# A change to a kernel

A Trainium2 kernel in Tile. Each change is traced through the code before it is run; then its result is given, and at the end why.

## The inputs

From the reference program:

~~~python
D_MODEL = 2048
BATCH = 1
SEQ = 512
DEPTH = 1
HEAD_DIM = 128
N_HEADS = D_MODEL // HEAD_DIM
N_FOX_HEADS = N_HEADS // 2
N_NSA_HEADS = N_HEADS - N_FOX_HEADS
NSA_GROUP = 4
NSA_KV_HEADS = N_NSA_HEADS // NSA_GROUP
D_MIX = (N_FOX_HEADS + N_NSA_HEADS) * HEAD_DIM
CMP_BLOCK = 32
CMP_STRIDE = 16
SLC_BLOCK = 64
SLC_TOPK = 16
WINDOW = 512
Q_BLOCK = 128
D_FF = -(-8 * D_MODEL // (3 * 256)) * 256
RMS_EPS = 1e-6
NEG_INF = -1e30
FORCE_SCORE = 1e9
FOX_W = N_FOX_HEADS * HEAD_DIM
NSA_W = N_NSA_HEADS * HEAD_DIM
KV_W = NSA_KV_HEADS * HEAD_DIM
IN_SPLITS = (FOX_W, FOX_W, FOX_W, N_FOX_HEADS, NSA_W, KV_W, KV_W, KV_W, KV_W, KV_W, KV_W, 3 * N_NSA_HEADS)
IN_WIDTH = sum(IN_SPLITS)
kernel_name = "hybrid_fox_nsa_parallel_heads"
_drawn_inputs = setup_inputs
def setup_inputs(seed: int = 0) -> dict:
    key = jax.random.key(seed)
    ks = jax.random.split(key, 20)
    f32 = jnp.float32
    nrm = lambda k, shape, s: jax.random.normal(k, shape, f32) * s
    gain = lambda k, shape: 1.0 + 0.02 * jax.random.normal(k, shape, f32)
    L = DEPTH
    return {
        "x": nrm(ks[0], (BATCH, SEQ, D_MODEL), 1.0),
        "attn_norm": gain(ks[1], (L, D_MODEL)),
        "w_in": nrm(ks[2], (L, D_MODEL, IN_WIDTH), D_MODEL ** -0.5),
        "fox_forget_bias": 3.0 + 0.5 * jax.random.normal(ks[3], (L, N_FOX_HEADS), f32),
        "fox_q_norm": gain(ks[4], (L, HEAD_DIM)),
        "fox_k_norm": gain(ks[5], (L, HEAD_DIM)),
        "nsa_q_norm": gain(ks[6], (L, HEAD_DIM)),
        "cmp_k_norm": gain(ks[7], (L, HEAD_DIM)),
        "slc_k_norm": gain(ks[8], (L, HEAD_DIM)),
        "win_k_norm": gain(ks[9], (L, HEAD_DIM)),
        "cmp_pos_k": nrm(ks[10], (L, CMP_BLOCK, HEAD_DIM), 0.02),
        "cmp_pos_v": nrm(ks[11], (L, CMP_BLOCK, HEAD_DIM), 0.02),
        "cmp_w_k": nrm(ks[12], (L, CMP_BLOCK, HEAD_DIM, HEAD_DIM), (CMP_BLOCK * HEAD_DIM) ** -0.5),
        "cmp_w_v": nrm(ks[13], (L, CMP_BLOCK, HEAD_DIM, HEAD_DIM), (CMP_BLOCK * HEAD_DIM) ** -0.5),
        "w_out": nrm(ks[14], (L, D_MIX, D_MODEL), D_MIX ** -0.5),
        "ffn_norm": gain(ks[15], (L, D_MODEL)),
        "w_gate": nrm(ks[16], (L, D_MODEL, D_FF), D_MODEL ** -0.5),
        "w_up": nrm(ks[17], (L, D_MODEL, D_FF), D_MODEL ** -0.5),
        "w_down": nrm(ks[18], (L, D_FF, D_MODEL), D_FF ** -0.5),
    }
def setup_inputs(seed=0):
    import zlib
    import numpy as np
    out = dict(_drawn_inputs(seed))
    spreads = {}
    factors = {'attn_norm': 4.775,
     'fox_q_norm': 8.0,
     'fox_k_norm': 8.0,
     'nsa_q_norm': 8.0,
     'cmp_k_norm': 8.0,
     'slc_k_norm': 8.0,
     'win_k_norm': 8.0,
     'cmp_pos_k': 31.684,
     'cmp_pos_v': 25.34,
     'ffn_norm': 3.953}
    for name, (base, spread) in spreads.items():
        noise = np.random.default_rng([zlib.crc32(name.encode()), seed]).standard_normal(out[name].shape)
        drawn = base * np.exp(spread * noise) if base else spread * noise
        out[name] = __import__('jax').numpy.asarray(drawn.astype(out[name].dtype))
    for name, factor in factors.items():
        out[name] = (out[name] * factor).astype(out[name].dtype)
    return out
~~~

## The kernel

This version passes the check below.

~~~python
from contextlib import ExitStack
import concourse.bass as bass
import concourse.tile as tile
from concourse import mybir
from concourse._compat import with_exitstack
from concourse.masks import make_identity
F32 = mybir.dt.float32
FR = mybir.dt.float32r
AF = mybir.ActivationFunctionType
OP = mybir.AluOpType
AX = mybir.AxisListType
PSUM = bass.MemoryType.PSUM
P = 128
D = 2048
T = 512
NK = D // P
HD = 128
NH = 8
NB = T // P
DFF = 5632
NF = DFF // P
NJ = NF // 2
NG = 4
HALF = 8
SCALE = HD ** -0.5
EPS = 1e-6
BIG = 1e30
FAR = 1e33
V_FQ, V_FK, V_NQ, V_CK, V_SK, V_WK = range(6)
V_AN = 6
V_FN = V_AN + NK
V_PK = V_FN + NK
V_PV = V_PK + 32
V_N = V_PV + 32
POFF = (0, 128, 384, 768)
TOFF = (0, 512, 1024, 896)
PROD = ((1, 2, 0, 0), (6, 1, 1, 0), (0, 0, 2, 0), (5, 5, 0, 1), (3, 4, 1, 1), (4, 3, 2, 1), (2, 6, 3, 0))
FORM = 2 * 7 * 256
@with_exitstack
def hybrid_layer(ctx: ExitStack, tc: tile.TileContext, xT, vec, ffb, wfg, wfirst, win, cmpw, wout, wgu, wdn, out):
    nc = tc.nc
    pers = ctx.enter_context(tc.tile_pool(name="pers", bufs=1))
    att = ctx.enter_context(ExitStack())
    wst_ = ctx.enter_context(ExitStack())
    wpl = wst_.enter_context(tc.tile_pool(name="wpl", bufs=1, side="right"))
    oxp = att.enter_context(tc.tile_pool(name="oxp", bufs=1))
    ap_ = att.enter_context(tc.tile_pool(name="att", bufs=1))
    ps = ctx.enter_context(tc.tile_pool(name="ps", bufs=1, space=PSUM))
    nc.scalar.preload_act_table_set("natural_log_exp_and_others")
    bigm = pers.tile([P, 16 * 2 * T], FR, name="bigm")
    def big(i):
        return bigm[:, i * 2 * T:(i + 1) * 2 * T].rearrange("p (s t) -> p s t", s=2)
    def ftile(name):
        return pers.tile([P, T], F32, tag="f", name=name, bufs=4)
    def split(dst, src, scale=None, neg=None):
        if scale is None:
            nc.scalar.activation(dst[:, 0], src, AF.Copy)
            nc.vector.tensor_tensor(dst[:, 1], src, dst[:, 0].bitcast(F32), op=OP.subtract)
        else:
            nc.scalar.activation(dst[:, 0], src, AF.Copy, scale=scale)
            nc.vector.scalar_tensor_tensor(dst[:, 1], src, scale, dst[:, 0].bitcast(F32),
                                           op0=OP.mult, op1=OP.subtract)
    def load_w(src, name):
        n = src.shape[-1]
        st = wpl.tile([P, HALF * P], F32, tag="ws", name=f"ws_{name}", bufs=3)
        nc.sync.dma_start(st[:, :n], src)
        wp = wpl.tile([P, 2, HALF * P], FR, tag="wp", name=f"wp_{name}", bufs=2)
        split(wp[:, :, :n], st[:, :n])
        return wp
    def mm3(o, lh, ll, rh, rl, start, stop):
        nc.tensor.matmul(o, lh, rh, start=start, stop=False)
        nc.tensor.matmul(o, lh, rl, start=False, stop=False)
        nc.tensor.matmul(o, ll, rh, start=False, stop=stop)
    def run(steps):
        for _ in steps:
            pass
    def weave(main, side, n, m, d=0, r=0):
        done = 0
        for i, _ in enumerate(main):
            while done * (n - d) < (i + 1 - d) * (m - r) and next(side, side) is not side:
                done += 1
        run(side)
    def gemm_steps(o, srcs, mov, name):
        k = 0
        for j, src in enumerate(srcs):
            wp = load_w(src, f"{name}_{j}")
            for kk in range(src.shape[-1] // P):
                s = slice(kk * P, (kk + 1) * P)
                mm3(o, wp[:, 0, s], wp[:, 1, s], mov[k][:, 0, :], mov[k][:, 1, :],
                    k == 0, k == len(mov) - 1)
                k += 1
                yield
        assert k == len(mov)
    def gemm(*args):
        run(gemm_steps(*args))
    vt = pers.tile([P, V_N], F32, name="vt")
    nc.scalar.dma_start(vt, vec)
    def v1(i):
        return vt[:, i:i + 1]
    ident = pers.tile([P, P], F32, name="ident")
    make_identity(nc, ident)
    onesf = ftile("onesf")[:, :P]
    nc.vector.memset(onesf, 1.0)
    ones = pers.tile([P, P], FR, name="ones")
    nc.vector.tensor_copy(ones, onesf)
    identr = ap_.tile([P, NH], FR, name="identr")
    nc.vector.tensor_copy(identr, ident[:, :NH])
    def rsqrt(dst, src, n, tmp):
        nc.scalar.activation(dst, src, AF.Ln, scale=1.0 / n, bias=EPS)
        nc.scalar.activation(dst, dst, AF.Exp, scale=-0.5)
        nc.scalar.activation(tmp, dst, AF.Square)
        nc.vector.scalar_tensor_tensor(tmp, src, n * EPS, tmp, op0=OP.add, op1=OP.mult)
        nc.vector.tensor_scalar(tmp, tmp, -0.5 / n, 1.5, op0=OP.mult, op1=OP.add)
        nc.vector.tensor_tensor(dst, dst, tmp, op=OP.mult)
    def colsum(o, src, fr):
        split(fr, src)
        nc.tensor.matmul(o, ones, fr[:, 0], start=True, stop=False)
        nc.tensor.matmul(o, ones, fr[:, 1], start=False, stop=True)
    xg = []
    acc = pers.tile([P, T], F32, name="acc")
    rstd = pers.tile([P, T], F32, name="rstd")
    def row_rstd(name):
        fr = big(15) if name == "r2" else ap_.tile([P, 2, T], FR, tag="fr", name=f"fr_{name}")
        o = ps.tile([P, T], F32, tag="m", name=f"ps_{name}")
        colsum(o, acc, fr)
        rsqrt(rstd, o, float(D), ftile(f"tmp_{name}"))
    E = ap_.tile([P, T], F32, tag="ck", name="E")
    nc.gpsimd.iota(E, pattern=[[-1, T]], base=384, channel_multiplier=1, allow_small_or_imprecise_dtypes=True)
    nc.gpsimd.affine_select(E, E, pattern=[[-1, T]], compare_op=OP.is_ge, fill=FAR, base=384, channel_multiplier=1)
    dc = ap_.tile([P, NB, 32], F32, name="dc")
    nc.gpsimd.iota(dc, pattern=[[P, NB], [-16, 32]], base=-31, channel_multiplier=1, allow_small_or_imprecise_dtypes=True)
    mc = ap_.tile([P, NB, 32], F32, name="mc")
    nc.vector.tensor_scalar(mc, dc, 0.0, None, op0=OP.is_ge)
    nc.gpsimd.affine_select(dc, dc, pattern=[[P, NB], [-16, 32]], compare_op=OP.is_ge, fill=FAR, base=-31, channel_multiplier=1)
    pc = []
    for g in range(2):
        t = ap_.tile([P, NB, 64], F32, name=f"pc{g}")
        nc.vector.memset(t, 0.0)
        pc.append(t)
    gneg = ap_.tile([P, 2], F32, name="gneg")
    nc.vector.tensor_scalar_mul(gneg[:, 0:1], v1(V_FQ), -SCALE)
    nc.vector.tensor_scalar_mul(gneg[:, 1:2], v1(V_NQ), -SCALE)
    nproj = [0]
    def scaled(z, name, early=False):
        t = oxp.tile([P, T], F32, tag="ox", name=f"t_{name}", bufs=16) if early else ftile(f"t_{name}")
        nc.vector.tensor_tensor(t, z, rstd, op=OP.mult)
        return t
    def proj(name):
        z = ps.tile([P, T], F32, tag="g", name=f"ps_{name}", bufs=2)
        i = nproj[0]
        nproj[0] += 1
        yield from gemm_steps(z, [win[i, 0], win[i, 1]], xg, name)
        return scaled(z, name)
    live = {}
    def normed(name, gain, tag, bufs):
        t = yield from proj(name)
        sq = ftile(f"sq_{name}")
        nc.scalar.activation(sq, t, AF.Square)
        yield
        fr = ap_.tile([P, 2, T], FR, tag="fr", name=f"fr_{name}")
        o = ps.tile([P, T], F32, tag="m", name=f"ss_{name}")
        colsum(o, sq, fr)
        yield
        y = ftile(f"y_{name}")
        rsqrt(y, o, float(HD), ftile(f"tmp_{name}"))
        nc.vector.scalar_tensor_tensor(t, t, gain, y, op0=OP.mult, op1=OP.mult)
        r = ap_.tile([P, 2, T], FR, tag=tag, name=name, bufs=bufs)
        split(r, t)
        live[name] = r
    def value(name):
        t = yield from proj(name)
        yield
        o = ps.tile([P, T], F32, tag="t", name=f"vT_{name}", bufs=2)
        for i in range(NB):
            nc.tensor.transpose(o[:, i * P:(i + 1) * P], t[:, i * P:(i + 1) * P], ident)
        r = ap_.tile([P, 2, T], FR, tag="kv", name=name, bufs=5)
        split(r, o)
        live[name] = r
    class Branch:
        def __init__(self, name, q, k, v, nbs, gcol):
            self.name, self.q, self.k, self.v, self.nbs, self.gcol = name, q, k, v, nbs, gcol
        def scores(self):
            name, q, k = self.name, self.q, self.k
            self.p = p = ap_.tile([P, 1280], F32, tag="p", name=f"p_{name}", bufs=2)
            st = ap_.tile([P, 3, NB], F32, tag="st", name=f"st_{name}", bufs=4)
            for i in reversed(range(NB)):
                n = P * (i + 1)
                s = ps.tile([P, T], F32, tag="s", name=f"s_{name}{i}", bufs=2)
                qs = slice(i * P, n)
                mm3(s[:, :n], q[:, 0, qs], q[:, 1, qs], k[:, 0, :n], k[:, 1, :n], True, True)
                pi = p[:, POFF[i]:POFF[i] + n]
                nc.vector.tensor_tensor_reduce(pi, s[:, :n], self.nbs(i), 1.0, 3e38, OP.add, OP.min, st[:, 0, i:i + 1])
                nc.scalar.activation(pi, pi, AF.Exp, scale=-1.0, bias=st[:, 0, i:i + 1], accum_out=st[:, 1, i:i + 1])
                yield
            nc.vector.tensor_scalar_max(st[:, 2], st[:, 1], 1e-30)
            nc.vector.reciprocal(st[:, 2], st[:, 2])
            if self.gcol is not None:
                nc.vector.tensor_tensor(st[:, 2], st[:, 2], gate[:, :, self.gcol], op=OP.mult)
            for i in reversed(range(NB)):
                pi = p[:, POFF[i]:POFF[i] + P * (i + 1)]
                nc.vector.tensor_scalar_mul(pi, pi, st[:, 2, i:i + 1])
        def transposes(self):
            name, p = self.name, self.p
            self.pt = pt = ap_.tile([P, 2, 1280], FR, tag="pt", name=f"pt_{name}")
            for js in ((0,), (1, 3), (2,)):
                b = ps.tile([P, T], F32, tag="t", name=f"pT_{name}{js[0]}", bufs=2)
                o0 = TOFF[js[0]]
                w = 0
                for j in js:
                    for i in range(j, NB):
                        c = TOFF[j] - o0 + (i - j) * P
                        nc.tensor.transpose(b[:, c:c + P], p[:, POFF[i] + j * P:POFF[i] + (j + 1) * P], ident)
                        w += P
                split(pt[:, :, o0:o0 + w], b[:, :w])
                yield
        def pv(self, o, start, stop):
            v, pt = self.v, self.pt
            for n, j in enumerate((0, 1, 3, 2)):
                c = slice(TOFF[j], TOFF[j] + T - j * P)
                vs = slice(j * P, (j + 1) * P)
                mm3(o[:, j * P:], v[:, 0, vs], v[:, 1, vs], pt[:, 0, c], pt[:, 1, c],
                    start and n == 0, stop and n == NB - 1)
                yield
    oT = {}
    def keep(h, o):
        oT[h] = oxp.tile([P, T], F32, tag="ox", name=f"o{h}", bufs=16)
        nc.scalar.activation(oT[h], o, AF.Copy)
    def windows(which, pos):
        for half in range(2):
            if half == 0:
                xb = [ap_.tile([P, 2, T], FR, tag="q", name=f"xb_{which}{hl}", bufs=2) for hl in range(2)]
                xb = [b.rearrange("p g t -> p (g t)") for b in xb]
            else:
                xb = ap_.tile([P, 2, 1280], FR, tag="pt", name=f"xb_{which}")
                xb = [xb[:, hl, :2 * T] for hl in range(2)]
            for g in range(2):
                c = slice(g * T, (g + 1) * T)
                tmp = ftile(f"xt_{which}{half}{g}")
                pv = vt[:, None, pos + 16 * half:pos + 16 * half + 16].to_broadcast([P, 32, 16])
                nc.vector.tensor_tensor(tmp.rearrange("p (n l) -> p n l", l=16),
                                        tokens[which][g].rearrange("p (n l) -> p n l", l=16), pv, op=OP.add)
                nc.scalar.activation(xb[0][:, c], tmp, AF.Copy)
                nc.vector.tensor_tensor(xb[1][:, c], tmp, xb[0][:, c].bitcast(F32), op=OP.subtract)
                yield
            live[which, half] = xb
    def compress(which):
        z = ps.tile([P, 2, P], F32, tag="m", name=f"z_{which}")
        wi = 0 if which == "kc" else 4
        for b in range(8):
            st = oxp.tile([P, T], F32, tag="ox", name=f"ws_{which}{b}", bufs=16)
            nc.sync.dma_start(st, cmpw[wi + b // 2, :, b % 2 * T:(b % 2 + 1) * T])
            wp = ap_.tile([P, 2, T], FR, tag="kv", name=f"wp_{which}{b}", bufs=5)
            split(wp, st)
            for jj in range(4):
                l = 4 * b + jj
                xh, xl = live[which, l // 16]
                m = 64 if l < 16 else 63
                ws = slice(jj * P, (jj + 1) * P)
                at = bass.ds(l, m, step=16)
                nc.tensor.matmul(z[:m], xh[:, at], wp[:, :, ws], start=(l == 0), stop=False)
                nc.tensor.matmul(z[:m, 0], xl[:, at], wp[:, 0, ws], start=False, stop=(l == 31))
                yield
        r = ftile(f"zs_{which}")[:64, :P]
        nc.scalar.activation(r, z[:64, 0], AF.Copy)
        nc.vector.tensor_tensor(r, r, z[:64, 1], op=OP.add)
        if which == "kc":
            zks = ftile("zks")[:64, :P]
            ss = ap_.tile([64, 4], F32, name="ss")
            nc.scalar.activation(zks, r, AF.Square, accum_out=ss[:, 0:1])
            rsqrt(ss[:, 1:2], ss[:, 0:1], float(HD), ss[:, 2:3])
            nc.vector.tensor_scalar_mul(zks, r, ss[:, 1:2])
            yield
            zkT = ps.tile([P, 64], F32, tag="t", name="zkT", bufs=2)
            nc.tensor.transpose(zkT, zks, ident[:64, :64])
            split(Kc, zkT, v1(V_CK))
        else:
            split(Vc, r)
    def compressed(h, q, o):
        g = h // 4
        slope = 2.0 ** -(h + 1)
        s = ps.tile([P, NB, 64], F32, tag="m", name=f"sc{h}")
        gs = slice(32 * g, 32 * g + 32)
        for i in range(NB):
            qs = slice(i * P, (i + 1) * P)
            nc.tensor.matmul(s[:, i, :], q[:, 0, qs], Kc[:, :, gs], start=True, stop=False)
            nc.tensor.matmul(s[:, i, 32:64], q[:, 1, qs], Kc[:, 0, gs], start=False, stop=True)
        t = ap_.tile([P, NB, 32], F32, tag="ct", name=f"ct{h}", bufs=2)
        st = ap_.tile([P, 3, NB], F32, tag="st", name=f"stc{h}", bufs=4)
        nc.vector.scalar_tensor_tensor(t, dc, slope, s[:, :, 0:32], op0=OP.mult, op1=OP.add)
        nc.vector.tensor_tensor(t, t, s[:, :, 32:64], op=OP.add)
        nc.vector.tensor_reduce(st[:, 0], t, axis=AX.X, op=OP.min)
        nc.vector.tensor_tensor(t, t, st[:, 0, :, None].to_broadcast([P, NB, 32]), op=OP.subtract)
        nc.scalar.activation(t, t, AF.Exp, scale=-1.0)
        nc.vector.tensor_tensor(t, t, mc, op=OP.mult)
        nc.vector.tensor_reduce(st[:, 1], t, axis=AX.X, op=OP.add)
        nc.vector.tensor_scalar_max(st[:, 2], st[:, 1], 1e-30)
        nc.vector.reciprocal(st[:, 2], st[:, 2])
        nc.vector.tensor_tensor(st[:, 2], st[:, 2], gate[:, :, 3 * h], op=OP.mult)
        nc.vector.tensor_tensor(pc[g][:, :, gs], t, st[:, 2, :, None].to_broadcast([P, NB, 32]), op=OP.mult)
        yield
        b = ps.tile([P, T], F32, tag="t", name=f"pcT{h}", bufs=2)
        for i in range(NB):
            nc.tensor.transpose(b[:64, i * P:(i + 1) * P], pc[g][:, i, :], ident)
        pt = ap_.tile([P, 2, T], FR, tag="fr", name=f"ptc{h}")
        split(pt[:64], b[:64])
        yield
        mm3(o, Vc[:, 0], Vc[:, 1], pt[:64, 0], pt[:64, 1], False, False)
        yield
    gate = ap_.tile([P, NB, 24], F32, name="gate")
    cumr = ap_.tile([P, 2, T], FR, name="cumr")
    ncq = ap_.tile([P, NB, NH], F32, name="ncq")
    Kc = ap_.tile([P, 2, 64], FR, name="Kc")
    Vc = ap_.tile([64, 2, P], FR, name="Vc")
    tokens = {}
    def gates():
        tp = ps.tile([P, NB, 64], F32, tag="t", name="ps_fgT", bufs=2)
        for i in range(NB):
            nc.tensor.transpose(tp[:, i, :], tokens["fg"][:64, i * P:(i + 1) * P], ident[:64, :64])
        yield
        tf = ftile("tf")[:, :NB * 32].rearrange("p (i c) -> p i c", c=32)
        nc.scalar.activation(tf, tp[:, :, :32], AF.Copy)
        nc.vector.tensor_tensor(tf, tf, tp[:, :, 32:], op=OP.add)
        bf = ap_.tile([P, NH], F32, name="bf")
        nc.sync.dma_start(bf, bass.AP(tensor=ffb.tensor, offset=ffb.offset, ap=[[0, P], [1, NH]]))
        nc.scalar.activation(gate, tf[:, :, 8:32], AF.Exp, scale=-1.0)
        nc.vector.tensor_scalar_add(gate, gate, 1.0)
        nc.vector.reciprocal(gate, gate)
        lf = ap_.tile([P, 3, NB, NH], F32, name="lf")
        nc.vector.tensor_tensor(lf[:, 0], tf[:, :, 0:8], bf[:, None, :].to_broadcast([P, NB, NH]), op=OP.add)
        nc.vector.scalar_tensor_tensor(lf[:, 1], lf[:, 0], -1.0, lf[:, 0], op0=OP.mult, op1=OP.min)
        nc.scalar.activation(lf[:, 1], lf[:, 1], AF.Exp)
        nc.scalar.activation(lf[:, 1], lf[:, 1], AF.Ln, bias=1.0)
        nc.vector.scalar_tensor_tensor(lf[:, 2], lf[:, 0], 0.0, lf[:, 1], op0=OP.min, op1=OP.subtract)
        lfr = ap_.tile([P, 2, NB, NH], FR, name="lfr")
        split(lfr, lf[:, 2])
        tri = ap_.tile([P, T], FR, tag="fr", name="tri")
        trif = ftile("trif")
        nc.vector.memset(trif, 1.0)
        nc.gpsimd.affine_select(trif, trif, pattern=[[1, T]], compare_op=OP.is_ge, fill=0.0, base=0, channel_multiplier=-1)
        nc.vector.tensor_copy(tri, trif)
        yield
        cu = ps.tile([P, T], F32, tag="m", name="ps_cum")
        for j in range(NB):
            for hl in range(2):
                nc.tensor.matmul(cu[:NH, j * P:], lfr[:, hl, j, :], tri[:, :T - j * P],
                                 start=(j == 0 and hl == 0), stop=(j == NB - 1 and hl == 1))
        yield
        cum = ftile("cum")
        nc.vector.tensor_copy(cum[:NH], cu[:NH])
        split(cumr[:NH], cum[:NH])
        yield
        tq = ps.tile([P, NB, NH], F32, tag="t", name="ps_cq", bufs=2)
        for i in range(NB):
            nc.tensor.transpose(tq[:, i, :], cum[:NH, i * P:(i + 1) * P], ident[:NH, :NH])
        nc.vector.tensor_scalar_mul(ncq, tq, -1.0)
    def nsa(h):
        g = h // 4
        q = live.pop(f"qn{h}")
        nb = ap_.tile([P, T], F32, tag="nb", name=f"nb{h}", bufs=2)
        nc.gpsimd.tensor_scalar(nb, E, 2.0 ** -(h + 1), 0.0, op0=OP.mult, op1=OP.add)
        o = ps.tile([P, T], F32, tag="o", name=f"on{h}")
        s, w = [Branch(f"{b}{h}", q, live[f"k{m}{g}"], live[f"v{m}{g}"],
                       lambda i: nb[:, T - P * (i + 1):], 3 * h + c)
                for b, m, c in (("s", "s", 1), ("w", "w", 2))]
        c = compressed(h, q, o)
        yield from s.scores()
        yield from w.scores()
        next(c)
        yield
        yield from s.transposes()
        next(c)
        yield
        yield from s.pv(o, True, False)
        yield from c
        yield from w.transposes()
        yield from w.pv(o, False, True)
        keep(NH + h, o)
    def fox(h):
        q, k, v = [live.pop(f"{m}f{h}") for m in "qkv"]
        b = ps.tile([P, T], F32, tag="m", name=f"ck{h}")
        for hl in range(2):
            nc.tensor.matmul(b, identr[:NH, h:h + 1].to_broadcast([NH, P]), cumr[:NH, hl],
                             start=(hl == 0), stop=(hl == 1))
        ck = ap_.tile([P, T], F32, tag="ck", name=f"ckb{h}")
        nc.scalar.activation(ck, b, AF.Copy)
        yield
        o = ps.tile([P, T], F32, tag="o", name=f"of{h}")
        def nbs(i):
            n = P * (i + 1)
            nb = ap_.tile([P, T], F32, tag="nb", name=f"nbf{h}{i}", bufs=2)
            nc.gpsimd.tensor_scalar(nb[:, :n], ck[:, :n], ncq[:, i, h:h + 1], 1.0, op0=OP.add, op1=OP.mult)
            nc.gpsimd.affine_select(nb[:, n - P:n], nb[:, n - P:n], pattern=[[-1, P]], compare_op=OP.is_ge,
                                    fill=BIG, base=0, channel_multiplier=1)
            return nb[:, :n]
        f = Branch(f"f{h}", q, k, v, nbs, None)
        yield from f.scores()
        yield from f.transposes()
        yield from f.pv(o, True, True)
        keep(h, o)
    def chain(*gens):
        for g in gens:
            yield from g
    def nsa_q(h):
        return normed(f"qn{h}", gneg[:, 1:2], "q", 2)
    def fox_qkv(h):
        yield from normed(f"qf{h}", gneg[:, 0:1], "q", 2)
        yield from normed(f"kf{h}", v1(V_FK), "kv", 5)
        yield from value(f"vf{h}")
    first = [ps.tile([P, T], F32, tag=tag, name=f"ps_first{i}", bufs=n)
             for i, (tag, n) in enumerate((("s", 2), ("s", 2), ("t", 2), ("t", 2), ("o", 1)))]
    for k in range(NK):
        xs = oxp.tile([P, T], F32, tag="ox", name=f"x_{k}", bufs=16)
        nc.sync.dma_start(xs, xT[k])
        ws = oxp.tile([P, T], F32, tag="ox", name=f"w0_{k}", bufs=16)
        nc.sync.dma_start(ws, wfirst[k])
        t = big(k)
        split(t, xs, v1(V_AN + k))
        wp = wpl.tile([P, 2, HALF * P], FR, tag="wp", name=f"w0p_{k}", bufs=2)
        split(wp[:, :, :T], ws)
        if k == 0:
            wst = wpl.tile([P, HALF * P], F32, tag="ws", name="ws_fg", bufs=3)[:, :NK * 32]
            nc.sync.dma_start(wst, wfg)
            wst = wst.rearrange("p (k c) -> p k c", c=32)
            wf = wpl.tile([P, NK, 2, 32], FR, tag="wp", name="wf", bufs=2)
            nc.scalar.activation(wf[:, :, 0], wst, AF.Copy)
            nc.vector.tensor_tensor(wf[:, :, 1], wst, wf[:, :, 0].bitcast(F32), op=OP.subtract)
        for j in range(4):
            c = slice(j * P, (j + 1) * P)
            mm3(first[j], wp[:, 0, c], wp[:, 1, c], t[:, 0], t[:, 1], k == 0, k == NK - 1)
        for hl in range(2):
            nc.tensor.matmul(first[4][:64], wf[:, k], t[:, hl], start=(k == 0 and hl == 0),
                             stop=(k == NK - 1 and hl == 1))
        if k == 0:
            nc.scalar.activation(acc, xs, AF.Square)
        else:
            sq = ftile(f"sq{k}")
            nc.scalar.activation(sq, xs, AF.Square)
            nc.vector.tensor_tensor(acc, acc, sq, op=OP.add)
        xg.append(t)
    ks0 = normed("ks0", v1(V_SK), "kv", 5)
    next(ks0)
    row_rstd("r1")
    def unload():
        for j, which in enumerate(("kc", "vc")):
            tokens[which] = []
            for g in range(2):
                tokens[which].append(scaled(first[2 * j + g], f"{which}{g}", True))
                yield
        fg = oxp.tile([P, T], F32, tag="ox", name="fg", bufs=16)
        nc.vector.tensor_tensor(fg[:64], first[4][:64], rstd[:64], op=OP.mult)
        tokens["fg"] = fg
        yield
    N, NS, F, FS = 18, 26, 53, 12
    weave(ks0, unload(), N, 5, 9)
    weave(value("vs0"), windows("kc", V_PK), N - 1, 4, 4)
    weave(normed("kw0", v1(V_WK), "kv", 5), chain(compress("kc"), windows("vc", V_PV)), N, 37)
    weave(value("vw0"), compress("vc"), N - 1, 32)
    weave(nsa_q(0), gates(), N, 4, 2)
    for h in range(3):
        weave(nsa_q(h + 1), nsa(h), N, NS, 7, 17)
    weave(normed("ks1", v1(V_SK), "kv", 5), nsa(3), N, NS, 7, 17)
    run(value("vs1"))
    run(normed("kw1", v1(V_WK), "kv", 5))
    run(value("vw1"))
    run(nsa_q(4))
    for h in range(4, 7):
        weave(nsa_q(h + 1), nsa(h), N, NS, 7, 17)
    weave(chain(normed("qf0", gneg[:, 0:1], "q", 2), normed("kf0", v1(V_FK), "kv", 5)), nsa(7), 2 * N, NS, 6)
    run(value("vf0"))
    for h in range(NH - 1):
        weave(fox_qkv(h + 1), fox(h), F, FS, 4, 0)
    last = fox(NH - 1)
    order = list(range(NH, 2 * NH)) + list(range(NH))
    om = []
    for i, h in enumerate(order[:-1]):
        t = big(i)
        split(t, oT[h])
        om.append(t)
    run(last)
    t = big(NK - 1)
    split(t, oT[NH - 1])
    om.append(t)
    att.close()
    ffp = ctx.enter_context(tc.tile_pool(name="ffp", bufs=1, reuse_waits="tile"))
    dr = ctx.enter_context(tc.tile_pool(name="dr", bufs=1, space=bass.MemoryType.DRAM))
    x1d = [dr.tile([P, T], F32, name=f"x1d{n}") for n in range(NK)]
    ad = [dr.tile([P, 2, T], F32, name=f"ad{j}") for j in range(NJ)]
    formm = ffp.tile([P, 6 * FORM], FR, name="formm")
    def cut(m, at, n):
        return m[:, at:at + n]
    where = [(formm, i * FORM) for i in range(6)] + [(bigm, 0), (bigm, 3 * FORM)]
    forms = [cut(m, at, FORM).rearrange("p (s f t) -> p s f t", s=2, f=7) for m, at in where]
    def make_forms(pair, raw):
        nc.vector.tensor_tensor(raw[:, 3:5], raw[:, 7:8].to_broadcast([P, 2, 256]), raw[:, 0:3:2], op=OP.subtract)
        nc.vector.tensor_tensor(raw[:, 5], raw[:, 4], raw[:, 0], op=OP.subtract)
        nc.vector.tensor_tensor(raw[:, 6], raw[:, 5], raw[:, 1], op=OP.add)
        split(forms[pair].rearrange("p s f t -> p s (f t)"), raw[:, 0:7].rearrange("p f t -> p (f t)"))
    for m in range(NK):
        pair, second = m // 2, m % 2
        n = pair + HALF * second
        z = ps.tile([P, T], F32, tag="g", name=f"po{n}", bufs=2)
        steps = gemm_steps(z, [wout[n, 0], wout[n, 1]], om, f"o{n}")
        if m == NK - 1:
            for _ in range(4):
                next(steps)
            make_forms(HALF - 2, late)
        run(steps)
        xr = ftile(f"xr{n}")
        nc.sync.dma_start(xr, xT[n])
        t = ftile(f"x1_{n}")
        nc.vector.tensor_tensor(t, z, xr, op=OP.add)
        nc.scalar.dma_start(x1d[n], t)
        if not second:
            raw = ffp.tile([P, 8, 256], F32, tag="r", name=f"raw{pair}", bufs=2)
        nc.scalar.activation(raw[:, 1:3] if second else raw[:, 0:8:7], t.rearrange("p (h t) -> p h t", h=2), AF.Copy,
                             scale=v1(V_FN + n))
        sq = xr
        nc.scalar.activation(sq, t, AF.Square)
        if m == 0:
            nc.vector.tensor_copy(acc, sq)
        else:
            nc.vector.tensor_tensor(acc, acc, sq, op=OP.add)
        if second:
            if pair == HALF - 2:
                late = raw
            else:
                make_forms(pair, raw)
    cnt = [0, 0]
    wst_.close()
    fpl = ctx.enter_context(tc.tile_pool(name="fpl", bufs=1, side="right", reuse_waits="tile"))
    def hl_tile():
        cnt[1] += 1
        return cut(bigm, FORM * (2 - cnt[1] % 2), FORM)
    def group(src):
        i = cnt[0]
        cnt[0] += 1
        pool, tag, bufs = (ffp, "r", 2) if i % 3 else (fpl, "r0", 1)
        r = pool.tile([P, 8, 256], F32, tag=tag, name=f"r{i}", bufs=bufs)
        w = hl_tile().rearrange("p (s f c) -> p s f c", s=2, f=7)
        nc.sync.dma_start(r[:, 0:4].rearrange("p f c -> p (f c)"), src)
        nc.vector.tensor_tensor(r[:, 4:6], r[:, 1:3], r[:, 0:1].to_broadcast([P, 2, 256]), op=OP.add)
        nc.vector.tensor_tensor(r[:, 6], r[:, 4], r[:, 2], op=OP.add)
        nc.vector.tensor_tensor(r[:, 7], r[:, 6], r[:, 3], op=OP.add)
        split(w.rearrange("p s f c -> p s (f c)"), r[:, 1:8].rearrange("p f c -> p (f c)"))
        return w
    def evict(q, name):
        c = fpl.tile([P, 2, T], F32, tag="c", name=f"c_{name}", bufs=4)
        live[name] = c
        e = ftile(f"e_{name}")
        s1, v = e[:, 0:256], e[:, 256:512]
        u = c[:, 0, 256:512]
        nc.scalar.activation(s1, q[2][:, 0:256], AF.Copy)
        nc.vector.tensor_tensor(c[:, 0].rearrange("p (h t) -> p h t", h=2), q[0].rearrange("p (h t) -> p h t", h=2),
                                s1[:, None, :].to_broadcast([P, 2, 256]), op=OP.add)
        yield
        nc.vector.tensor_tensor(v, q[2][:, 256:512], u, op=OP.subtract)
        nc.vector.tensor_tensor(c[:, 1].rearrange("p (h t) -> p h t", h=2), q[1].rearrange("p (h t) -> p h t", h=2),
                                v[:, None, :].to_broadcast([P, 2, 256]), op=OP.add)
        yield
        nc.vector.tensor_tensor(u, u, q[1][:, 256:512], op=OP.subtract)
        nc.vector.tensor_tensor(u, q[3][:, 0:256], u, op=OP.add)
    def gate_out(j, q):
        if j == 0:
            row_rstd("r2")
        yield from evict(q, f"g{j}")
        g = live[f"g{j}"]
        nc.vector.tensor_tensor(g, g, rstd[:, None, :].to_broadcast([P, 2, T]), op=OP.mult)
        nc.scalar.activation(g, g, AF.Silu)
        yield
    def up_out(j, q):
        yield from evict(q, f"u{j}")
        g, u = live.pop(f"g{j}"), live.pop(f"u{j}")
        nc.vector.tensor_tensor(u, u, g, op=OP.mult)
        nc.scalar.dma_start(ad[j], u)
        yield
    SETS = (("s", "s", "t", "t"), ("g", "g", "o", "m"))
    BUFS = {"s": 2, "t": 2, "g": 2, "o": 1, "m": 1}
    pending = iter(())
    for j in range(NJ):
        for which in range(2):
            if j == 0 and which == 1:
                next(pending)
            q = [ps.tile([P, T], F32, tag=tag, name=f"q{which}{j}_{i}", bufs=BUFS[tag])
                 for i, tag in enumerate(SETS[which])]
            for g in range(NG):
                w = group(wgu[which, j, g])
                for kk in range(2):
                    k = 2 * g + kk
                    a = forms[k]
                    cs = slice(kk * P, (kk + 1) * P)
                    for fa, fb, b, h in PROD:
                        o = q[b][:, h * 256:(h + 1) * 256]
                        for n, (wp, xp) in enumerate(((0, 0), (0, 1), (1, 0))):
                            nc.tensor.matmul(o, w[:, wp, fb, cs], a[:, xp, fa], start=(k == 0 and h == 0 and n == 0),
                                             stop=(k == HALF - 1 and n == 2), skip_group_check=True)
                next(pending, None)
            run(pending)
            pending = (up_out if which else gate_out)(j, q)
    def wdown(p, k):
        st = fpl.tile([P, HALF * P], F32, tag="c", name=f"wd{p}_{k}", bufs=4)
        wp = hl_tile()[:, :2 * HALF * P].rearrange("p (s c) -> p s c", s=2)
        nc.sync.dma_start(st, wdn[p, k])
        split(wp, st)
        return wp
    def adown(p, k):
        if k % 2 == 0:
            live["a"] = ffp.tile([P, 2, T], F32, tag="r", name=f"a{p}_{k}", bufs=2)
            nc.sync.dma_start(live["a"], ad[k // 2])
        t = cut(formm, (p * NF + k) % 21 * 2 * T, 2 * T).rearrange("p (s t) -> p s t", s=2)
        split(t, live["a"][:, k % 2])
        return t
    for p in range(2):
        z = [ps.tile([P, T], F32, tag=tag, name=f"pd{p}{i}", bufs=BUFS[tag])
             for i, tag in enumerate(SETS[0] + SETS[1])]
        for k in range(0, NF, 2):
            wa = []
            for kk in (k, k + 1):
                wp = wdown(p, kk)
                wa.append((kk, wp, adown(p, kk)))
                if kk == 0 and p == 0:
                    next(pending)
            order = [(x, n) for h in range(2) for x in wa for n in range(4 * h, 4 * h + 4)]
            if 0 < k < NF - 2:
                order = [(x, n) for x in wa for n in range(HALF)]
            for (kk, wp, a), n in order:
                c = slice(n * P, (n + 1) * P)
                mm3(z[n], wp[:, 0, c], wp[:, 1, c], a[:, 0], a[:, 1], kk == 0, kk == NF - 1)
            run(pending)
        for n in range(HALF):
            m = p * HALF + n
            xr = ftile(f"x1r{m}")
            nc.sync.dma_start(xr, x1d[m])
            y = ftile(f"y{m}")
            nc.vector.tensor_tensor(y, z[n], rstd, op=OP.mult)
            nc.vector.tensor_tensor(y, y, xr, op=OP.add)
            nc.sync.dma_start(out[m], y)
def _tiles(w, np):
    k, n = w.shape
    w = w.reshape(2, k // (2 * P), P, n // P, P)
    return np.ascontiguousarray(w.transpose(3, 0, 2, 1, 4)).reshape(n // P, 2, P, -1)
def _blocks(w, np):
    w = w.reshape(2, NG, 2, P, -1, 2, P)
    w = np.stack([w[0, ..., 1, :], w[0, ..., 0, :], w[1, ..., 1, :], w[1, ..., 0, :]])
    return np.ascontiguousarray(w.transpose(4, 1, 3, 0, 2, 5)).reshape(-1, NG, P, 4 * 2 * P)
def kernel(x, attn_norm, w_in, fox_forget_bias, fox_q_norm, fox_k_norm, nsa_q_norm, cmp_k_norm, slc_k_norm,
           win_k_norm, cmp_pos_k, cmp_pos_v, cmp_w_k, cmp_w_v, w_out, ffn_norm, w_gate, w_up, w_down):
    import numpy as np
    import concourse.bacc as bacc
    from concourse.bass_utils import run_bass_kernel_spmd
    def f(a):
        return np.asarray(a)[0]
    wi = f(w_in)
    cut = {}
    at = 0
    for name, width in (("qf", 1024), ("kf", 1024), ("vf", 1024), ("ff", 8), ("qn", 1024), ("kc", 256), ("vc", 256),
                        ("ks", 256), ("vs", 256), ("kw", 256), ("vw", 256), ("gt", 24)):
        cut[name] = at
        at += width
    names = []
    for g in range(2):
        names += [(m, g) for m in ("ks", "vs", "kw", "vw")] + [("qn", 4 * g + r) for r in range(4)]
    for h in range(NH):
        names += [("qf", h), ("kf", h), ("vf", h)]
    cols = [wi[:, cut[m] + P * i:cut[m] + P * (i + 1)] for m, i in names]
    fg = np.concatenate([wi[:, cut["ff"]:cut["ff"] + 8], wi[:, cut["gt"]:cut["gt"] + 24]], axis=1)
    vec = np.concatenate(
        [np.stack([f(a) for a in (fox_q_norm, fox_k_norm, nsa_q_norm, cmp_k_norm, slc_k_norm, win_k_norm)], axis=1),
         f(attn_norm).reshape(NK, P).T, f(ffn_norm).reshape(NK, P).T, f(cmp_pos_k).T, f(cmp_pos_v).T], axis=1)
    wo = f(w_out).reshape(2, NH * P, D)[::-1].reshape(D, D)
    cw = [f(w).reshape(4, 8, P, P).transpose(0, 2, 1, 3).reshape(4, P, 8 * P) for w in (cmp_w_k, cmp_w_v)]
    wd = f(w_down).reshape(NF, P, 2, HALF * P).transpose(2, 0, 1, 3)
    arrays = {
        "xT": f(x).T.reshape(NK, P, T),
        "vec": vec,
        "ffb": f(fox_forget_bias),
        "wfg": fg.reshape(NK, P, 32).transpose(1, 0, 2).reshape(P, NK * 32),
        "wfirst": wi[:, cut["kc"]:cut["kc"] + 4 * P].reshape(NK, P, 4 * P),
        "win": _tiles(np.concatenate(cols, axis=1), np),
        "cmpw": np.concatenate(cw, axis=0),
        "wout": _tiles(wo, np),
        "wgu": np.stack([_blocks(f(w_gate), np), _blocks(f(w_up), np)]),
        "wdn": wd,
    }
    arrays = {n: np.ascontiguousarray(a) for n, a in arrays.items()}
    nc = bacc.Bacc("TRN2", target_bir_lowering=False, num_devices=1)
    args = [nc.dram_tensor(n, a.shape, mybir.dt.from_np(a.dtype), kind="ExternalInput").ap()
            for n, a in arrays.items()]
    args.append(nc.dram_tensor("out", (NK, P, T), F32, kind="ExternalOutput").ap())
    with tile.TileContext(nc) as tc:
        hybrid_layer(tc, *args)
    r = run_bass_kernel_spmd(nc, [arrays], core_ids=[0])
    y = r.results[0]["out"]
    return np.ascontiguousarray(y.reshape(D, T).T)[None]
~~~

## The check

Each version is built for the chip and then run in the instruction-level simulator with its race detector on. The run must end, and the outputs must be finite and agree with the reference within bounds. A version can fail by a data race, a semaphore race, a deadlock, NaN or inf, wrong values, a read of memory that it has not written, or a refusal by the build. The simulator fills memory that was never written with NaN and refuses most reads of bytes that still belong to an earlier tile. Tile gives a tile its slot at its first write; tiles of one tag take their slots in the order in which the code first writes them, while other ready work may be reordered; a deadlock over slots is found when the kernel is built. The race detector takes semaphore waits and drains, with what follows from them, as order. Queue order serves between TensorE's matmuls and transposes, except in the row-tile case below; on another engine it does not order a compute instruction's write after an earlier compute instruction's read, whatever the distance. It also counts as data races, when nothing orders them, two engines on one PSUM bank and 32-partition quadrant, reads included; two matmuls from different row tiles of one tiling mode into one bank and quadrant; and two Pool instructions in which different Q7 cores both read or both write the same 16 partitions, the cores being counted from each operand's start partition. A wait on an engine's compute instruction covers its earlier compute instructions. Most reads of SBUF or PSUM bytes last written under another tensor's name are refused, padding included.

## Change 1, to the kernel above

~~~diff
--- before.py
+++ after.py
@@ -41,12 +41,14 @@
     nc = tc.nc
     pers = ctx.enter_context(tc.tile_pool(name="pers", bufs=1))
     att = ctx.enter_context(ExitStack())
+    ctx.enter_context(tc.tile_pool(name="pad", bufs=1, side="right")).tile([P, 16], F32, name="pad")
     wst_ = ctx.enter_context(ExitStack())
     wpl = wst_.enter_context(tc.tile_pool(name="wpl", bufs=1, side="right"))
     oxp = att.enter_context(tc.tile_pool(name="oxp", bufs=1))
     ap_ = att.enter_context(tc.tile_pool(name="att", bufs=1))
     ps = ctx.enter_context(tc.tile_pool(name="ps", bufs=1, space=PSUM))
     nc.scalar.preload_act_table_set("natural_log_exp_and_others")
+    vt = pers.tile([P, V_N], F32, name="vt")
     bigm = pers.tile([P, 16 * 2 * T], FR, name="bigm")
     def big(i):
         return bigm[:, i * 2 * T:(i + 1) * 2 * T].rearrange("p (s t) -> p s t", s=2)
@@ -93,7 +95,6 @@
         assert k == len(mov)
     def gemm(*args):
         run(gemm_steps(*args))
-    vt = pers.tile([P, V_N], F32, name="vt")
     nc.scalar.dma_start(vt, vec)
     def v1(i):
         return vt[:, i:i + 1]
@@ -528,15 +529,15 @@
     cnt = [0, 0]
     wst_.close()
     fpl = ctx.enter_context(tc.tile_pool(name="fpl", bufs=1, side="right", reuse_waits="tile"))
-    def hl_tile():
-        cnt[1] += 1
-        return cut(bigm, FORM * (2 - cnt[1] % 2), FORM)
+    def ctile(name):
+        return fpl.tile([P, 2, T], F32, tag="c", name=name, bufs=4)
+    spare = [ctile(f"c_{i}") for i in range(4)]
     def group(src):
         i = cnt[0]
         cnt[0] += 1
         pool, tag, bufs = (ffp, "r", 2) if i % 3 else (fpl, "r0", 1)
         r = pool.tile([P, 8, 256], F32, tag=tag, name=f"r{i}", bufs=bufs)
-        w = hl_tile().rearrange("p (s f c) -> p s f c", s=2, f=7)
+        w = cut(bigm, FORM * (1 + i % 2), FORM).rearrange("p (s f c) -> p s f c", s=2, f=7)
         nc.sync.dma_start(r[:, 0:4].rearrange("p f c -> p (f c)"), src)
         nc.vector.tensor_tensor(r[:, 4:6], r[:, 1:3], r[:, 0:1].to_broadcast([P, 2, 256]), op=OP.add)
         nc.vector.tensor_tensor(r[:, 6], r[:, 4], r[:, 2], op=OP.add)
@@ -544,7 +545,7 @@
         split(w.rearrange("p s f c -> p s (f c)"), r[:, 1:8].rearrange("p f c -> p (f c)"))
         return w
     def evict(q, name):
-        c = fpl.tile([P, 2, T], F32, tag="c", name=f"c_{name}", bufs=4)
+        c = spare.pop() if spare else ctile(f"c_{name}")
         live[name] = c
         e = ftile(f"e_{name}")
         s1, v = e[:, 0:256], e[:, 256:512]
@@ -561,6 +562,7 @@
         nc.vector.tensor_tensor(u, q[3][:, 0:256], u, op=OP.add)
     def gate_out(j, q):
         if j == 0:
+            yield
             row_rstd("r2")
         yield from evict(q, f"g{j}")
         g = live[f"g{j}"]
@@ -573,13 +575,11 @@
         nc.vector.tensor_tensor(u, u, g, op=OP.mult)
         nc.scalar.dma_start(ad[j], u)
         yield
-    SETS = (("s", "s", "t", "t"), ("g", "g", "o", "m"))
+    SETS = (("s", "s", "t", "o"), ("g", "g", "m", "t"))
     BUFS = {"s": 2, "t": 2, "g": 2, "o": 1, "m": 1}
     pending = iter(())
     for j in range(NJ):
         for which in range(2):
-            if j == 0 and which == 1:
-                next(pending)
             q = [ps.tile([P, T], F32, tag=tag, name=f"q{which}{j}_{i}", bufs=BUFS[tag])
                  for i, tag in enumerate(SETS[which])]
             for g in range(NG):
@@ -598,7 +598,7 @@
             pending = (up_out if which else gate_out)(j, q)
     def wdown(p, k):
         st = fpl.tile([P, HALF * P], F32, tag="c", name=f"wd{p}_{k}", bufs=4)
-        wp = hl_tile()[:, :2 * HALF * P].rearrange("p (s c) -> p s c", s=2)
+        wp = cut(formm, (p * NF + k) % 6 * 4 * T, 4 * T).rearrange("p (s c) -> p s c", s=2)
         nc.sync.dma_start(st, wdn[p, k])
         split(wp, st)
         return wp
@@ -606,34 +606,47 @@
         if k % 2 == 0:
             live["a"] = ffp.tile([P, 2, T], F32, tag="r", name=f"a{p}_{k}", bufs=2)
             nc.sync.dma_start(live["a"], ad[k // 2])
-        t = cut(formm, (p * NF + k) % 21 * 2 * T, 2 * T).rearrange("p (s t) -> p s t", s=2)
+        t = cut(formm, 24 * T + (p * NF + k) % 9 * 2 * T, 2 * T).rearrange("p (s t) -> p s t", s=2)
         split(t, live["a"][:, k % 2])
         return t
     for p in range(2):
         z = [ps.tile([P, T], F32, tag=tag, name=f"pd{p}{i}", bufs=BUFS[tag])
              for i, tag in enumerate(SETS[0] + SETS[1])]
-        for k in range(0, NF, 2):
-            wa = []
-            for kk in (k, k + 1):
-                wp = wdown(p, kk)
-                wa.append((kk, wp, adown(p, kk)))
-                if kk == 0 and p == 0:
-                    next(pending)
-            order = [(x, n) for h in range(2) for x in wa for n in range(4 * h, 4 * h + 4)]
-            if 0 < k < NF - 2:
-                order = [(x, n) for x in wa for n in range(HALF)]
-            for (kk, wp, a), n in order:
-                c = slice(n * P, (n + 1) * P)
-                mm3(z[n], wp[:, 0, c], wp[:, 1, c], a[:, 0], a[:, 1], kk == 0, kk == NF - 1)
-            run(pending)
-        for n in range(HALF):
+        def finish(n):
             m = p * HALF + n
-            xr = ftile(f"x1r{m}")
-            nc.sync.dma_start(xr, x1d[m])
+            if n % 4 == 0:
+                live["x"] = fpl.tile([P, 4, T], F32, tag="r0", name=f"x1r{m}", bufs=1)
+                for i in range(4):
+                    nc.sync.dma_start(live["x"][:, i], x1d[m + i])
             y = ftile(f"y{m}")
             nc.vector.tensor_tensor(y, z[n], rstd, op=OP.mult)
-            nc.vector.tensor_tensor(y, y, xr, op=OP.add)
+            nc.vector.tensor_tensor(y, y, live["x"][:, n % 4], op=OP.add)
             nc.sync.dma_start(out[m], y)
+        def block(ks, parts, last=False):
+            wa = []
+            for k in ks:
+                wp = wdown(p, k)
+                wa.append((k, wp, adown(p, k)))
+                if p == 0:
+                    next(pending, None)
+            for ns in parts:
+                for k, wp, a in wa:
+                    for n in ns:
+                        c = slice(n * P, (n + 1) * P)
+                        mm3(z[n], wp[:, 0, c], wp[:, 1, c], a[:, 0], a[:, 1], k == 0, k == NF - 1)
+                if last:
+                    for n in ns:
+                        finish(n)
+        halves = [range(4), range(4, HALF)]
+        block((0, 1), halves)
+        for k in range(2, NF - 4, 2):
+            block((k, k + 1), [range(HALF)])
+        run(pending)
+        if p == 0:
+            block(range(NF - 4, NF - 2), [range(HALF)])
+            block(range(NF - 2, NF), halves, True)
+        else:
+            block(range(NF - 4, NF), [(n,) for n in range(HALF)], True)
 def _tiles(w, np):
     k, n = w.shape
     w = w.reshape(2, k // (2 * P), P, n // P, P)
~~~

### Trace

**Step 1. The hunks.**
- A: new right-side pool `pad`, one [128,16] F32 tile (64 B per partition), opened before `wst_`.
- B: `vt` (102 × 4 = 408 B) is allocated before `bigm`, and the later line goes.
- C: `hl_tile` goes. Four tiles of tag "c" are created up front in `spare`, and `group` cuts `bigm` at `FORM * (1 + i % 2)`.
- D: `evict` takes `spare.pop()` while any remain.
- E: `gate_out` for j == 0 yields before `row_rstd("r2")`.
- F: `SETS` becomes (s,s,t,o) and (g,g,m,t), and the `next(pending)` before the first up set's tiles goes.
- G: `wdown` weights move to `formm`, 6 slots of 4T elements. `adown` uses 9 slots of 2T from 24T.
- H: the down loop becomes `block`/`finish`, and the residual is loaded as a [128,4,512] tile of tag "r0".

**Step 2. Space (A, B).** The attention phase per partition is:
- pers: 65536 + 8192 + 408 + 512 + 512 + 2048 + 2048 = 79256.
- oxp: 32768.
- `ap_`: about 70552.
- wpl: 12288 + 16384 = 28672.

The sum is 211248, or 211312 with the pad, against about 208 KiB. Rounding the small tiles adds roughly a hundred bytes. In the out-projection phase, 79256 + 86016 (`formm`) + 16384 ("r") + 28672 + 64 = 210392. Both fit. `wst_.close()` pops `wpl`, which lies above the pad, so the right-hand stack order holds.

**Step 3. Moved `vt`.** The DMA `nc.scalar.dma_start(vt, vec)` still precedes every `v1(...)` use. `bigm` shifts by 408 B, a multiple of 4, so fp32 operands stay aligned.

**Step 4. `group` cuts.** At i = 0 the old counter gave 2 − 1 = 1 and the new formula gives 1. At i = 1 both give 2, and i = 175 gives 2 again. The range FORM..3·FORM (3584..10752) misses `forms[6]` (0..3584) and `forms[7]` (10752..14336). It also misses `big(15)` (15360..16384), used by r2's split.

**Step 5. `spare`.** Does reversed popping disturb slots? A slot is given at first write. The gate-0 evict writes c_3, the next evict c_2 and so on, and all four are used by j = 1's evicts. Shapes equal the old ones. Nothing reads a c tile before `evict` writes it: `c[:, 0]` is written before `u` inside it is read.

**Step 6. PSUM slots in the first gate and up sets (E, F).** The banks are s 2, t 2, g 2, o 1, m 1, eight in all, so "m" has a single slot. In the gate set at j = 0 the tiles are s, s, t, o, with no m. `pending` becomes `gate_out(0, q)`, not yet started.

Up set, j = 0:
- q[2] = `q1_0_2` has tag m. In g = 0, the third `PROD` entry `(0, 0, 2, 0)` writes b = 2, so `q1_0_2` takes the m slot there.
- After g = 0, `next(pending, None)` reaches only the new bare `yield`.
- After g = 1, the next one runs `row_rstd("r2")`. It creates `o = ps.tile(..., tag="m", name="ps_r2")`, and `colsum` writes it by matmul.

The code therefore first writes `ps_r2` after `q1_0_2`, and it needs the slot that `q1_0_2` holds. The old order ran `row_rstd` before any m write of the up set.

**Step 7. Can `q1_0_2` be released first?** Its remaining accesses are the matmuls of g = 1..3 and the reads in `evict(q, "u0")`. The later matmuls do not need rstd, so reordering may put them ahead of the blocked colsum. The matmuls alone therefore do not close a cycle.

The reads are `nc.scalar.activation(s1, q[2][:, 0:256], AF.Copy)` and the subtract into `v`. Both write `e = ftile("e_u0")`, tag "f". Code order of first writes in tag f is `tmp_r2`, then `e_g0`, then `e_u0`. `tmp_r2` is first written by `nc.scalar.activation(tmp, dst, AF.Square)` in `rsqrt`. Its input `dst` comes from `nc.scalar.activation(dst, src, AF.Ln, ...)`, and `src` is `ps_r2`.

**Step 8. The cycle written out.**
- `ps_r2`'s first matmul waits for the m slot, held by `q1_0_2`.
- `q1_0_2`'s release waits for the read that writes `e_u0`.
- `e_u0`'s first write comes after `tmp_r2`'s, since tiles of one tag keep code order.
- `tmp_r2`'s write waits for the Ln of `ps_r2`.

Four free f slots would not help, because order within the tag binds and not the count. No other m slot exists. `ps_r2` cannot jump ahead of `q1_0_2` either, by the same ordering rule on tag m.

**Step 9. Is the second `next` truly in that trip?** `range(NG)` gives 4 calls in the up set: bare yield, then r2 plus the first evict part, then the second part, then the third with the rstd multiply. `run(pending)` finishes what is left, and only then is `up_out(0, q)` assigned. Its evict is necessarily later in the code than r2. The cycle stands.

**Step 10. `formm` slots (G).** Six slots of 2048 fill 0..12288 = 24T. Nine of 1024 end at 21504 = 6·FORM, the tile's exact end. The final block of four k values needs 4 of 6 and 4 of 9 slots. Tile tracks the overlap with the forms as accesses of the same tile, so neither an out-of-bounds access nor a race appears.

**Step 11. Down loop (H).** p = 0: k = 0,1; then pairs 2..39; then 40,41; then 42,43. p = 1: the same up to 39, then 40..43 in one block. Each k is used once, start at 0 and stop at 43. `finish` loads four x1d rows at n = 0 and n = 4 and reads `n % 4`. Values and indices agree.

**Step 12. Weighing.** The slot cycle on the one m bank, between the up set's third accumulator and `ps_r2`, does not depend on timing, and it is found while the kernel is built, before any simulation. Space, cuts and the down loop show no competing fault. The forecast is a deadlock at build.

Verdict before the run: it deadlocks (chance of passing: 5 in 100).

### Result

The version deadlocked.

~~~text
DeadlockException: Deadlock detected!
Tile ps_r2_7562 (needed by I-7565, InstMatmult from kernel.py::118) is waiting for a slot of tag 'm' of pool 'ps' (bufs=1); all of that tag's slots are held by q10_2_7462.
Tile q01_0_7681 (needed by I-7692, InstMatmult from kernel.py::594) is waiting for a slot of tag 's' of pool 'ps' (bufs=2); all of that tag's slots are held by q00_0_7260, q00_1_7261.
Tile q01_2_7683 (needed by I-7698, InstMatmult from kernel.py::594) is waiting for a slot of tag 't' of pool 'ps' (bufs=2); all of that tag's slots are held by q00_2_7262, q10_3_7463.
Tile q01_3_7684 (needed by I-7710, InstMatmult from kernel.py::594) is waiting for a slot of tag 'o' of pool 'ps' (bufs=1); all of that tag's slots are held by q00_3_7263.
Tile r13_7946 (needed by I-7947, InstDMACopy from kernel.py::541) is waiting for a slot of tag 'r' of pool 'ffp' (bufs=2); all of that tag's slots are held by r10_7788, r11_7841.
Tile r15_8050 (needed by I-8051, InstDMACopy from kernel.py::541) is waiting for a slot of tag 'r0' of pool 'fpl' (bufs=1); all of that tag's slots are held by r12_7894.
If the tiles on a line above must be live at the same time, raise bufs= for their tag or give some of them another tag.
  line 702, in kernel: with tile.TileContext(nc) as tc:
~~~

## Trying a fix

Steps 6 to 9 found this fault. The message's first line has `ps_r2_7562` waiting for the only slot of tag 'm', held by `q10_2_7462`, which is the trace's `q1_0_2`. A repair must write `ps_r2` before it; the gate set at j == 0 leaves that bank free.

~~~diff
--- before.py
+++ after.py
@@ -562,7 +562,4 @@
         nc.vector.tensor_tensor(u, q[3][:, 0:256], u, op=OP.add)
     def gate_out(j, q):
-        if j == 0:
-            yield
-            row_rstd("r2")
         yield from evict(q, f"g{j}")
         g = live[f"g{j}"]
@@ -578,5 +575,8 @@
     SETS = (("s", "s", "t", "o"), ("g", "g", "m", "t"))
     BUFS = {"s": 2, "t": 2, "g": 2, "o": 1, "m": 1}
-    pending = iter(())
+    def late_norm():
+        yield
+        row_rstd("r2")
+    pending = late_norm()
     for j in range(NJ):
         for which in range(2):
~~~

In the first gate set, `ps_r2` is now written after g = 1 and `q1_0_2` comes later. `tmp_r2` precedes `e_g0` and `e_u0`, so the cycle is open. `acc` is complete by then, and `big(15)` misses the cuts of `group` and waits for the out projection. No space is added. The down loop's slots for c, r0 and the eight banks are the remaining hidden risk; recounted, they release in order, so a pass is likely. Chance of passing: 87 in 100.

The patched version passed the check.

The run confirms that the early `ps_r2` opens the cycle and that nothing behind it fails; the patched version was not run on a chip, and no hunk is proven alone. The patch cures the fault. It places r2 in the first gate set instead of the first up set. "A repair must write `ps_r2` before it" is too narrow: `evict` reads no `rstd`, so `row_rstd("r2")` could follow the gate's `evict` with `ps_r2` under tag "o", whose bank `q00_3` has given up by then. That repair was not run.

## Why change 1 failed

The rule that decides is stated with the check: tiles of one tag are first written in code order. It binds on "m" and again on "f", and with one "m" slot the two orders close a ring. That the ring closes through the first writes of tag "f" is likely rather than shown: the message names no "f" tile, but all four q00 tiles still being held fits it.

Before the change there was one "m" tile per up set too, but `next(pending)` ran before that set's matmuls, so `ps_r2` came first.

On a chip. The build stops while the instructions are being ordered, so no program exists and nothing reaches a chip.

The trace in hindsight. The forecast was right, by the real cause; steps 6 to 9 decided it. False in step 6, repeated in steps 7 and 8: "`q1_0_2` has tag m"; `f"q{which}{j}_{i}"` gives `q10_2`. The first try's cause repeats that name. In step 3 "`bigm` shifts by 408 B" leaves out the padding of `vt` to a multiple of 32 B, which makes it 416; fp32 alignment holds all the same. These numbers recount: 211248 and 210392 bytes, i = 175 giving 2, 12288 + 9216 = 21504. The failing version's build stopped before its `formm` slots and down loop were run; the patched version keeps those lines and passed with them.

To carry over. When a change gives tiles other tags or moves first writes in the code, as an extra `yield` in a deferred generator does, list the first writes per tag in code order. For each tile that finds all slots of its tag held, check that a holder can be released without anything that depends on the tile queued behind it, other tags' order included.
